# A change to a kernel

A Trainium2 kernel in raw Bass. Each change is traced through the code before it is run; then its result is given, and at the end why.

## The inputs

From the reference program:

~~~python
D_MODEL = 1024
BATCH = 1
SEQ = 256
DEPTH = 2
N_META = 16
DEEPNORM_ALPHA = (2 * DEPTH) ** 0.25
DEEPNORM_BETA = (8 * DEPTH) ** -0.25
LN_EPS = 1e-5
RG_WIDTH = 1344
RG_BLOCKS = 8
RG_BLOCK_W = RG_WIDTH // RG_BLOCKS
RG_CONV_W = 4
RG_C = 8.0
GLA_HEADS = 4
GLA_DK = D_MODEL // 2 // GLA_HEADS
GLA_DV = D_MODEL // GLA_HEADS
GLA_QK = GLA_HEADS * GLA_DK
GLA_VD = GLA_HEADS * GLA_DV
GLA_RANK = 16
GLA_TAU = 16.0
GLA_CHUNK = 64
GLA_PAD = (-N_META) % GLA_CHUNK
D_FF = 3584
N_EXPERTS = 8
TOP_K = 2
N_REC = (DEPTH + 1) // 2
N_GLA = DEPTH // 2
DEPTH_2 = 1
CHUNK = 64
Q_BLOCK = 128
EPS = 1e-6
MLA_HEADS = 8
MLA_NOPE = 64
MLA_ROPE = 32
MLA_QK = MLA_NOPE + MLA_ROPE
MLA_V = 64
MLA_Q_LORA = 384
MLA_KV_LORA = 256
ROPE_THETA = 10000.0
DIFF_HEADS = 4
DIFF_HEAD_DIM = 64
DIFF_V = 2 * DIFF_HEAD_DIM
REL_BUCKETS = 32
REL_MAX_DIST = 128
MIX_WIDTH = MLA_HEADS * MLA_V + DIFF_HEADS * DIFF_V
IN_WIDTH = sum(IN_WIDTHS)
IN_SPLITS = np.cumsum(IN_WIDTHS)[:-1].tolist()
N_GROUPS = 4
def setup_inputs(seed=0):
    out = dict(first_inputs(seed))
    for name, value in second_inputs(seed + 1).items():
        if name != "x":
            out[name + "_2"] = value
    return out
def setup_inputs(seed=0):
    import zlib
    import numpy as np
    out = dict(_drawn_inputs(seed))
    spreads = {}
    factors = {'rg_b_gates': 8.0,
     'gla_b_gate': 3.771,
     'gla_norm_g': 8.0,
     'b_ada_2': 2.726,
     'norm1_g_2': 6.603,
     'mla_cq_g_2': 8.0,
     'mla_ckv_g_2': 8.0,
     'mla_q_g_2': 8.0,
     'mla_k_g_2': 8.0,
     'diff_q_g_2': 8.0,
     'diff_k_g_2': 8.0,
     'lambda_q1_2': 8.0,
     'lambda_k1_2': 7.549,
     'lambda_q2_2': 8.0,
     'lambda_k2_2': 5.703,
     'diff_subln_g_2': 4.345,
     'norm2_g_2': 2.77,
     'b_rg_2': 7.099,
     'b_re_2': 8.0}
    for name, (base, spread) in spreads.items():
        noise = np.random.default_rng([zlib.crc32(name.encode()), seed]).standard_normal(out[name].shape)
        drawn = base * np.exp(spread * noise) if base else spread * noise
        out[name] = __import__('jax').numpy.asarray(drawn.astype(out[name].dtype))
    for name, factor in factors.items():
        out[name] = (out[name] * factor).astype(out[name].dtype)
    return out
~~~

## The kernel

This version passes the check below. Parts that the changes do not touch are left out, as marked.

~~~python
from contextlib import ExitStack
import math
import numpy as np
import concourse.bass as bass
from concourse import mybir
F32 = mybir.dt.float32
F32R = mybir.dt.float32r
I32 = mybir.dt.int32
U32 = mybir.dt.uint32
ALU = mybir.AluOpType
ACT = mybir.ActivationFunctionType
AX = mybir.AxisListType
ALPHA = (2 * 2) ** 0.25
LN_EPS = 1e-5
RMS_EPS = 1e-6
# ... lines 16 to 21 stand in the diff
         (8, 24), (12, 25), (16, 26), (23, 27), (32, 28), (46, 29), (64, 30), (91, 31)]
TILES = [(2, 16, 0), (0, 128, 16), (1, 128, 144)]
XTILES = [(0, 128, 16), (1, 128, 144)]
QTILES = [(0, 128, 0), (1, 128, 128)]
C_ID, C_CM, C_SM, C_AM, C_IF, C_UP, C_IO, C_END = 0, 128, 256, 528, 912, 928, 1056, 1312
# ... lines 27 to 40 left out
class Sig:
    counting = True
    def __init__(self, sem):
        self.s, self.n, self.value = sem, 0, {}
    def up(self, *keys, by=1):
        self.n += by
        for key in keys:
            self.value[key] = self.n
        return by
    def label(self, key):
        self.value[key] = self.n
    def at(self, *key):
        return 1 if Sig.counting else self.value[key]
class Banks:
    def __init__(self, ps):
        self.ps, self.of = ps, {}
        self.again()
    def again(self):
        self.turn, self.back = 0, [()] * 8
    def take(self, e, *key):
        while self.back[self.turn] is None:
            self.turn = (self.turn + 1) % 8
        i = self.turn
        self.turn = (i + 1) % 8
        for sig, *mark in self.back[i]:
            e.wait_ge(sig.s, sig.at(*mark))
        self.back[i] = None
        assert not Sig.counting or key not in self.of, key
        self.of[key] = i
        return self.ps[i]
    def give(self, key, *backs):
        self.back[self.of[key]] = backs
    def __call__(self, *key):
        return self.ps[self.of[key]]
class Count:
    def __getattr__(self, name):
        return self.step
    def step(self, *args, **more):
# ... lines 79 to 83 left out
class Stream:
    def __init__(self, raw, hi, lo, pe):
        self.raw, self.hi, self.lo, self.pe = raw, hi, lo, pe
        self.chunks, self.split, self.index, self.stop = [], [], {}, None
    def add(self, key, rows, n, pieces, split=True, zero=False):
        i = len(self.chunks)
        if split:
            self.split.append(i)
# ... lines 92 to 98 stand in the diff
    sem = lambda name: ctx.enter_context(nc.semaphore(name))
    sb = lambda name, shape, dt=F32: ctx.enter_context(nc.sbuf_tensor(name, shape, dt))
    pe, act, dve, pool = (Sig(sem(f"s_{n}_done")) for n in ("pe", "act", "dve", "pool"))
    bank = Banks([ctx.enter_context(nc.psum_tensor(f"ps{i}", [128, 512], F32)) for i in range(8)])
    landed = {n: Sig(sem(f"s_{n}_in")) for n in (
        "ident", "x", "vec", "row", "cst", "ln0", "ln1", "ln2", "ln3", "rw1", "rw2", "wgu", "bgr", "ngb", "pos0", "pos1",
# ... lines 105 to 112 stand in the diff
    st = sb("st", [128, 8, 2, 6])
    mv = sb("mv", [128, 3, 2])
    rs = sb("rs", [128, 2, 32])
# ... lines 116 to 119 left out
    gates = sb("gates", [128, 2, 16])
    masks = sb("masks", [128, 2, 16])
    gw = sb("gw", [128, 2, 64])
    gi = sb("gi", [128, 2, 8], U32)
    colA = sb("colA", [128, 128])
    colB = sb("colB", [128, 18])
# ... lines 126 to 134 stand in the diff
    def by_blocks(w, j, p):
        return lambda s: [(s.rearrange("p (i n) -> p i n", i=2), w[2 * p * j:2 * p * j + 2 * p, :].rearrange("(i p) n -> p i n", p=p))]
# ... lines 137 to 140 left out
        for _ in range(n):
            j = next(n_ada)
            M.add(("ada", j), 128, CW, by_rows(w_ada, 256 * j, 8, 256), split=False)
    def gate_pieces(j):
        def pieces(s):
            v = s.rearrange("p (g k n) -> p g k n", g=2, k=3)
            a, b = wgt[:, 2 * j].rearrange("g c n -> c g n"), wgt[:, 2 * j + 1].rearrange("g c n -> c g n")
            return [(v[0:112, :, 0, 0:168], a[0:112]), (v[0:56, :, 1, 0:168], a[112:168]),
                    (v[56:112, :, 1, 168:336], b[0:56]), (v[0:112, :, 2, 168:336], b[56:168])]
# ... lines 150 to 174 left out
    for nm, o in (("gv", 1024), ("gr", 2048)):
# ... lines 176 to 181 left out
    def moe_order(ne, F):
        if F > 512:
            return [(x, e_) for e_ in range(ne) for x in "ud"]
        return [("u", 0)] + [y for e_ in range(ne) for y in [("u", e_ + 1)] * (e_ + 1 < ne) + [("d", e_)]]
    def plan_moe(S, key, ne, F, f):
        for what, e_ in moe_order(ne, F):
# ... lines 188 to 196 left out
    f1 = lambda e_: (d["moe_w_in"][0, e_][:, 0:3584], d["moe_w_in"][0, e_][:, 3584:7168], d["moe_w_out"][0, e_])
    f2 = lambda e_: (d["w_gate_2"][0, e_], d["w_up_2"][0, e_], d["w_down_2"][0, e_])
# ... lines 199 to 206 left out
    for j in range(5, 8):
        M.add(("wi", j), 128, CW, by_rows(w_i2, 256 * j, 8, 256))
# ... lines 209 to 215 stand in the diff
            self.S = Stream([Sig(sem(f"s_{key}_raw{i}_in")) for i in range(NRAW)], Sig(sem(f"s_{key}_hi")),
                            Sig(sem(f"s_{key}_lo")), self.pe)
            plan_moe(self.S, key, ne, F, f)
            self.bank = Banks(bank.ps)
        def again(self):
            self.S.again()
# ... lines 222 to 232 stand in the diff
        phase_ctx[0].close()
        phase_ctx[0] = ExitStack()
        at[0] += 1
    def ph(name, shape, dt=F32):
        return phase_ctx[0].enter_context(nc.sbuf_tensor(f"{name}_{at[0]}", shape, dt))
    vT = ph("vT", [112, 12, 8])
    sp = ph("sp", [112, 6, 12])
# ... lines 240 to 244 left out
    I = ph("I", [112, 12, T])
# ... lines 246 to 270 left out
    def moe_tiles(F):
        return dict(hh=ph("hh", [128, 2, 1024], F32R), hl=ph("hl", [128, 2, 1024], F32R),
                    ah=ph("ah", [128, max(F // 128, 8), 128], F32R), al=ph("al", [128, max(F // 128, 8), 128], F32R),
                    sg=ph("sg", [128, 2, 512]), sel=ph("sel", [128, 2, 2, 128], F32R),
                    selT=ph("selT", [128, 4 if F == 512 else 3, 2, 128], F32R), gs=ph("gs", [128, 4]),
                    yh=ph("yh", [128, 1024], F32R), yl=ph("yl", [128, 1024], F32R),
                    y=ph("y", [128, 2, 1024]), rk=ph("rk", [128, 2, 16]), one=ph("one", [128, 128]), cnt=ph("cnt", [128, 2]))
    w1 = moe_tiles(3584)
# ... lines 279 to 288 left out
    hn = sb("hn", [128, 2, 1024])
# ... lines 290 to 306 left out
    rk16 = ph("rk16", [128, 2, 8])
# ... lines 308 to 316 stand in the diff
    def mm3(e, o, lh, ll, rh, rl, start, stop):
# ... lines 318 to 320 left out
    def weights(e, S, key):
        i = S.index[key]
        _, rows, n, _, s, _ = S.chunks[i]
        if s is None:
            e.wait_ge(S.raw[i % NRAW].s, S.raw[i % NRAW].at(i))
            return raw[0:rows, i % NRAW, 0:n]
        e.wait_ge(S.lo.s, S.lo.at(s))
        return whi[0:rows, s % NSPL, 0:n], wlo[0:rows, s % NSPL, 0:n]
    def used(S, key):
# ... lines 330 to 334 left out
        _, rows, n, _, _, _ = S.chunks[i]
# ... lines 336 to 343 left out
        _, rows, n, _, _, _ = S.chunks[i]
# ... lines 345 to 369 left out
    def act_turn(e, key, tiles, nk, hi, gain=None, shift=None, tmp=None):
# ... lines 371 to 390 left out
    def dve_turn(e, key, tiles, nk, hi, lo, gain=None, shift=None, tmp=None):
# ... lines 392 to 404 left out
                e.scalar_tensor_tensor(ol, p, gain(k), oh.bitcast(F32), ALU.mult, ALU.subtract).then_inc(dve.s, dve.up((key, "lo", k)))
            else:
                e.tensor_tensor(ol, x, oh.bitcast(F32), ALU.subtract).then_inc(dve.s, dve.up((key, "lo", k)))
# ... lines 408 to 413 left out
        for _ in range(3):
# ... lines 415 to 421 left out
        for key in keys:
# ... lines 423 to 464 left out
    def dve_ln(e, key, tiles, ready, s, n_split, sums=True):
# ... lines 466 to 474 left out
        for t, n, _ in tiles:
# ... lines 476 to 478 left out
        for t, n, _ in tiles:
# ... lines 480 to 485 left out
        for _ in range(n_split):
            split_lo(e, M, s)
            s += 1
        for t, n, _ in tiles:
# ... lines 490 to 497 left out
        sig = landed[f"ln{i}"]
# ... lines 499 to 504 left out
        for t, n, _ in tiles:
# ... lines 506 to 508 left out
        for t, n, _ in tiles:
# ... lines 510 to 527 left out
        sig = landed["vec"]
        for o, n, s in ((0, 4, d["rg_conv_w"][0]), (4, 1, d["rg_conv_b"]), (5, 2, d["rg_b_gates"][0]), (7, 1, d["rg_lambda"])):
            e.dma_start(vec[o:o + n, :], s).then_inc(sig.s, sig.up(("all",), by=16))
        sig = landed["row"]
# ... lines 532 to 607 left out
        e.tensor_scalar(sp[:, 5, :], sp[:, 5, :], 4.0, None, ALU.mult).then_inc(dve.s, dve.up(("sp",)))
# ... lines 609 to 705 left out
        for _ in range(2):
# ... lines 707 to 725 left out
        for _ in range(2):
# ... lines 727 to 771 left out
        for _ in range(2):
# ... lines 773 to 879 left out
    on = vt
# ... lines 881 to 900 left out
    def pe_chan(e, key, j, first=None):
# ... lines 902 to 909 left out
    def pe_tokm(e, key, j, tiles, n, tx=None):
# ... lines 911 to 919 left out
    def pe_rows_out(e, key, acc, tiles, tx, between=(None,) * 4):
# ... lines 921 to 949 left out
        for hh in range(4):
# ... lines 951 to 1015 left out
        for _ in range(2):
# ... lines 1017 to 1023 left out
        e.activation(fl(E1), fl(lg), ACT.Exp, scale=1.0 / 16).then_inc(act.s, act.up(("E1",)))
        e.activation(fl(E2), fl(lg), ACT.Exp, scale=-1.0 / 16).then_inc(act.s, act.up(("E2",)))
        e.activation(fl(E3), fl(bb), ACT.Exp, scale=1.0 / 16).then_inc(act.s, act.up(("E3",)))
        e.wait_ge(dve.s, dve.at("dec2"))
        e.activation(fl(E4), fl(lg), ACT.Exp, scale=1.0 / 16).then_inc(act.s, act.up(("E4",)))
# ... lines 1029 to 1035 left out
        for key, tiles, dst, f in (("gv", TILES, vt, ACT.Copy), ("gr", XTILES, rt, ACT.Silu)):
# ... lines 1037 to 1045 left out
        for _ in range(2):
# ... lines 1047 to 1053 left out
        for _ in range(2):
# ... lines 1055 to 1065 left out
        for _ in range(2):
# ... lines 1067 to 1071 left out
        for hh in range(4):
# ... lines 1073 to 1079 left out
        for hh in range(4):
            e.tensor_tensor_scan(bb[:, hh, :], cst[:, C_SM:C_SM + T], lg[:, hh, :], 0.0, ALU.mult, ALU.add).then_inc(dve.s, dve.up())
        e.wait_ge(dve.s, dve.n)
        for hh in range(4):
# ... lines 1084 to 1088 left out
        for hh in range(4):
# ... lines 1090 to 1131 left out
                        e.tensor_copy(o, a).then_inc(dve.s, dve.up(("S", ch, pr)))
# ... lines 1133 to 1156 left out
        for _ in range(2):
# ... lines 1158 to 1175 left out
    PARTS = [("h", 0), ("l", 0), ("h", 1), ("l", 1)]
    def pe_moe_ranks(e, C, w, ne):
        p = C.bank.take(e, "rank", ne)
        up = cst[:, C_UP:C_UP + 128]
        e.matmul(p[:, 0:ne], up, masks[:, 0, 0:ne], start=True, stop=True)
        e.matmul(p[:, 16:16 + ne], up, masks[:, 1, 0:ne], start=True, stop=False)
        e.matmul(p[:, 16:16 + ne], w["one"][:, :], masks[:, 0, 0:ne], start=False, stop=True)
# ... lines 1183 to 1195 stand in the diff
        Y = {(t, q): bk.take(e, key, "Y", t, q) for t in range(2) for q in range(2)}
        steps = gather_steps(F)
        def choose_sel(x):
            sel = w["sel"][:, x % 2]
            p = bk.take(e, key, "sel", x)
            e.wait_ge(C.dve.s, C.dve.at(key, "sel", x))
            for t in range(2):
                e.transpose(p[:, 128 * t:128 * t + 128], sel[:, t, :].bitcast(F32), idn)
            for t in range(2):
                ins = e.matmul(p[:, 256:257], sel[:, t, :].bitcast(F32), gates[:, t, x:x + 1], start=t == 0, stop=t == 1)
            ins.then_inc(C.pe.s, C.pe.up((key, "sel", x)))
            bk.give((key, "sel", x), (C.act, key, "gs", x))
        def part(x, i):
            hl, q = PARTS[i]
            src, sel = w["hh" if hl == "h" else "hl"], w["sel"][:, x % 2]
# ... lines 1211 to 1225 left out
        def turn(x, j):
            n = nj * x + j
            p = bk.take(e, key, "turn", x, j)
            e.wait_ge(C.dve.s, C.dve.at(key, "mul", x, j))
            for i in range(4):
                ins = e.transpose(p[:, 128 * i:128 * i + 128], w["sg"][:, n % 2, 128 * i:128 * i + 128], idn)
            ins.then_inc(C.pe.s, C.pe.up((key, "turn", x, j)))
            bk.give((key, "turn", x, j), (C.dve, key, "act", x, j))
        def scatter(x, t):
            if t == 0:
                e.wait_ge(C.dve.s, C.dve.at(key, "yl", x, 1))
            for q in range(2):
                for n in ("yh", "yl"):
                    ins = e.matmul(Y[t, q][:, :], w["selT"][:, x % ns, t, :], w[n][:, 512 * q:512 * q + 512],
                                   start=(x == 0 and n == "yh"), stop=(x == ne - 1 and n == "yl"))
            ins.then_inc(C.pe.s, C.pe.up((key, "scat", x, t)))
# ... lines 1242 to 1311 left out
    def act_moe(e, C, key, ne, F, w, s, extra=None):
        ne, nf, nj, nb, ns = moe_shape(ne, F)
        S, bk = C.S, C.bank
        steps = gather_steps(F)
        def choose_sel(x):
            p = bk(key, "sel", x)
            e.wait_ge(C.pe.s, C.pe.at(key, "sel", x))
            if x >= ns:
                e.wait_ge(C.pe.s, C.pe.at(key, "scat", x - ns, 1))
            e.activation(w["selT"][:, x % ns].rearrange("p t n -> p (t n)"), p[:, 0:256], ACT.Copy).then_inc(C.act.s, C.act.up())
            if x >= ns:
                e.wait_ge(C.dve.s, C.dve.at(key, "yl", x - ns, 1))
            e.activation(w["gs"][:, x % ns:x % ns + 1], p[:, 256:257], ACT.Copy).then_inc(C.act.s, C.act.up((key, "gs", x)))
        def part(x, i):
            hl, q = PARTS[i]
            if hl == "l" and nb == 2:
                return
            u = 128 * (x % 2)
            e.wait_ge(C.pe.s, C.pe.at(key, "part", x, i))
            e.activation((xh if hl == "h" else xl)[:, 4 * q:4 * q + 4, u:u + 128],
                         bk(key, "part", x, i)[:, :].rearrange("p (k n) -> p k n", k=4), ACT.Copy).then_inc(
                             C.act.s, C.act.up((key, "part", x, i)))
# ... lines 1334 to 1341 left out
        def turn(x, j):
            o = nf * (x % nb) + 4 * j
            e.wait_ge(C.pe.s, C.pe.at(key, "turn", x, j))
            if x >= nb:
                e.wait_ge(C.pe.s, C.pe.at(key, "D", x - nb))
            e.activation(w["ah"][:, o:o + 4, :].rearrange("p k n -> p (k n)"), bk(key, "turn", x, j)[:, :], ACT.Copy).then_inc(
                C.act.s, C.act.up((key, "ah", x, j)))
# ... lines 1349 to 1402 left out
    def dve_moe(e, C, key, ne, F, w, s, r=0, into=None, extra=None):
        ne, nf, nj, nb, ns = moe_shape(ne, F)
        S, bk = C.S, C.bank
        steps = gather_steps(F)
        def choose(x):
            if x >= ne:
                return
            if x >= 2:
                e.wait_ge(C.pe.s, C.pe.at(key, "part", x - 2, 3))
            for t in range(2):
                e.tensor_scalar(w["sel"][:, x % 2, t, :], cst[:, C_IO + 128 * r:C_IO + 128 * r + 128], w["rk"][:, t, x:x + 1],
                                masks[:, t, x:x + 1], ALU.is_equal, ALU.mult).then_inc(C.dve.s, C.dve.up((key, "sel", x)))
        def part(x, i):
            hl, q = PARTS[i]
            if hl == "h" or nb == 1:
                return
            u = 128 * (x % 2)
            e.wait_ge(C.pe.s, C.pe.at(key, "part", x, i))
            e.tensor_copy(xl[:, 4 * q:4 * q + 4, u:u + 128], bk(key, "part", x, i)[:, :].rearrange("p (k n) -> p k n", k=4)).then_inc(
                C.dve.s, C.dve.up((key, "part", x, i)))
# ... lines 1423 to 1428 left out
        def turn(x, j):
            o = nf * (x % nb) + 4 * j
            e.wait_ge(C.act.s, C.act.at(key, "ah", x, j))
            oh, ol = (w[n][:, o:o + 4, :].rearrange("p k n -> p (k n)") for n in ("ah", "al"))
            e.tensor_tensor(ol, bk(key, "turn", x, j)[:, :], oh.bitcast(F32), ALU.subtract).then_inc(C.dve.s, C.dve.up((key, "act", x, j)))
# ... lines 1434 to 1461 left out
                        e.scalar_tensor_tensor(w["yl"][:, o], bk(key, "D", x, q)[:, :], gs, w["yh"][:, o].bitcast(F32),
                                               ALU.mult, ALU.subtract).then_inc(C.dve.s, C.dve.up((key, "yl", x, q)))
# ... lines 1464 to 1499 left out
    def wait_every(e, C, mark):
        for sig in (C.pe, C.act, C.dve):
            e.wait_ge(sig.s, sig.at(mark))
    def moe_again(e, C, key, ne, F, w, flag, engine, into=None):
        wait_every(e, main, "round_" + key)
        e.wait_ge(pool.s, pool.at("round_" + key))
        with e.If(e.value_load(flag[0:1, 0:1], min_val=0, max_val=1) != 0):
# ... lines 1507 to 1516 left out
            elif engine == "dve":
                for s in range(NSPL):
                    split_lo(e, C.S, s)
# ... lines 1520 to 1534 stand in the diff
        for t, _, cc in QTILES:
            for k in range(8):
                if t == 0:
                    e.wait_ge(dve.s, dve.at(tx, "lo", k))
                ins = mm3(e, p[:, 32 * t:32 * t + n], xh[:, k, cc:cc + 128], xl[:, k, cc:cc + 128], rwh[:, k, 0:n], rwl[:, k, 0:n],
                          k == 0, k == 7)
        ins.then_inc(pe.s, pe.up((key, "logits")))
        bank.give((key, "logits"), (dve, key, "logits"))
    logits = lambda key, n: bank(key, "logits")[:, 0:64].rearrange("p (t n) -> p t n", t=2)[:, :, 0:n]
# ... lines 1544 to 1561 left out
    def dve_top2_gates(e, key, n):
# ... lines 1563 to 1569 left out
        e.tensor_tensor(masks[:, :, 0:n], masks[:, :, 0:n], gw[:, :, 16:16 + n], ALU.add).then_inc(dve.s, dve.up((key, "masks")))
# ... lines 1571 to 1574 left out
        e.tensor_tensor(gates[:, :, 0:n], gates[:, :, 0:n], gw[:, :, 0:n], ALU.add).then_inc(dve.s, dve.up((key, "gates")))
    bcast = lambda nm: d[nm].partition_broadcast(128)
    def pe_route1(e):
        pe_router(e, "m1", 8, "rw1", "x4")
        e.wait_ge(dve.s, dve.at("m1", "one"))
        e.wait_ge(dve.s, dve.at("m1", "masks"))
        pe_moe_ranks(e, main, w1, 8)
        e.wait_ge(dve.s, dve.at("m1", "gates"))
        e.wait_ge(dve.s, dve.at("m1", "hl"))
# ... lines 1584 to 1601 stand in the diff
            e.wait_ge(s.s, s.at("end_gla"))
        for t in range(2):
            sig = landed[f"pos{t}"]
            e.dma_start(pi[:, t:t + 1], d["positions_2"][0, 128 * t:128 * t + 128].rearrange("(p a) -> p a", a=1)).then_inc(
                sig.s, sig.up(("all",), by=16))
        e.dma_start(pkb, bcast("positions_2")).then_inc(landed["posr"].s, landed["posr"].up(("all",), by=16))
# ... lines 1608 to 1612 left out
        for nm in ("pos0", "pos1", "posr", "relb"):
            e.wait_ge(landed[nm].s, landed[nm].at("all"))
        e.tensor_copy(pf[:, :], pi[:, :]).then_inc(dve.s, dve.up(("pf",)))
        for dst, src in ((i2, pkb), (j2, pi)):
# ... lines 1617 to 1629 left out
        for i, (_, bk) in enumerate(STEPS):
# ... lines 1631 to 1633 left out
    def pool_rel(e):
        e.wait_ge(landed["relb"].s, landed["relb"].at("all"))
        e.wait_ge(dve.s, dve.at("dl"))
        for hh in range(4):
            e.wait_ge(pool.s, pool.n)
            e.tensor_scalar(bias[:, hh, :], cst[:, C_AM:C_AM + 384], rb[:, 60 + hh:61 + hh], None, ALU.add).then_inc(pool.s, pool.up())
            for i, (th, _) in enumerate(STEPS):
                e.wait_ge(pool.s, pool.n)
                e.tensor_scalar(stp[:, :], rel[:, :], float(th), dl[:, i, hh:hh + 1], ALU.is_ge, ALU.mult).then_inc(pool.s, pool.up())
                e.wait_ge(pool.s, pool.n)
# ... lines 1644 to 1649 stand in the diff
    vv = pj[:, :, 0:512]
    k4 = [kk[:, t, :].rearrange("p (h n) -> p h n", n=96) for t in range(2)]
# ... lines 1652 to 1672 left out
    def pool_mid(e):
        pool_ln(e, 3, (dve, "dl"))
        sig = landed["small"]
# ... lines 1676 to 1690 left out
        e.tensor_scalar(hn[:, 1, :], h[:, 1, :], rs[:, 1, 1:2], None, ALU.mult).then_inc(dve.s, dve.up((key, "hn")))
    def act_tokm(e, key, j, tiles, s, dst, f=ACT.Copy):
        for t, n, _ in tiles:
# ... lines 1694 to 1776 left out
        bk = [bank.take(e, "values", B, t) for t in range(2)]
# ... lines 1778 to 1855 left out
        for t, _, cc in QTILES:
# ... lines 1857 to 2056 left out
    def dve_mid(e):
# ... lines 2058 to 2155 left out
                e.tensor_tensor(pj[:, t, a], bank("wo", t, q)[:, :], g1t[:, a], ALU.mult).then_inc(dve.s, dve.up(("gated", t, q)))
# ... lines 2157 to 2161 left out
        for t in range(2):
            e.wait_ge(dve.s, dve.n)
            e.tensor_tensor(hn[:, t, :], hn[:, t, :], gain2, ALU.mult).then_inc(dve.s, dve.up())
            e.wait_ge(dve.s, dve.n)
            e.tensor_tensor(hn[:, t, :], hn[:, t, :], shift2, ALU.add).then_inc(dve.s, dve.up())
# ... lines 2167 to 2172 stand in the diff
        for s in (pe, act, dve):
            e.wait_ge(s.s, s.at("end_mid"))
        sig = landed["br"]
        e.dma_start(br[:, 0:4], bcast("b_rg_2")).then_inc(sig.s, sig.up(by=16))
        e.dma_start(br[:, 4:20], bcast("b_re_2")).then_inc(sig.s, sig.up(("all",), by=16))
        pool.label(("round_m2",))
    def pe_route2(e):
        pe_router(e, "m2", 20, "rw2", "x7")
        e.wait_ge(dve.s, dve.at("m2", "one"))
        e.wait_ge(dve.s, dve.at("m2", "masks"))
        pe_moe_ranks(e, main, w2, 16)
        e.wait_ge(dve.s, dve.at("m2", "gates"))
        e.wait_ge(dve.s, dve.at("m2", "hl"))
# ... lines 2186 to 2192 stand in the diff
                act.s, act.up(("group",)))
        act_top2(e, "m2")
    def dve_route2(e):
        e.wait_ge(pe.s, pe.at("end_mid"))
# ... lines 2197 to 2203 stand in the diff
            dve.s, dve.up(("m2", "logits")))
# ... lines 2205 to 2215 left out
        for t in range(2):
            e.tensor_scalar(gm[:, t, :].rearrange("p (g n) -> p g n", n=4), groups, tw[:, t, 8:9], None, ALU.is_equal).then_inc(
# ... lines 2218 to 2225 left out
        dve_top2(e, "m2", 20, 16)
# ... lines 2227 to 2242 stand in the diff
            e.wait_ge(dve.s, dve.n)
            e.tensor_tensor(y2[:, t, :], y2[:, t, :], g2t[:, :], ALU.mult).then_inc(dve.s, dve.up())
            e.wait_ge(dve.s, dve.n)
            e.tensor_tensor(h[:, t, :], h[:, t, :], y2[:, t, :], ALU.add).then_inc(dve.s, dve.up(("result", t)))
    def sp_out(e):
        sig = landed["out"]
        for t in range(2):
            e.wait_ge(dve.s, dve.at("result", t))
            e.dma_start(out[0, 128 * t:128 * t + 128, :], h[:, t, :]).then_inc(sig.s, sig.up(("all",), by=16))
        e.wait_ge(sig.s, sig.at("all"))
    def sp_program(e):
        sp_setup(e)
# ... lines 2255 to 2261 stand in the diff
        pe_rg(e)
# ... lines 2263 to 2265 left out
        pe_moe(e, main, "m1", 8, 3584, w1)
        pe.label(("round_m1",))
# ... lines 2268 to 2276 stand in the diff
        s = act_rg(e)
# ... lines 2278 to 2280 left out
        act_moe(e, main, "m1", 8, 3584, w1, s)
# ... lines 2282 to 2292 stand in the diff
        s = dve_rg(e)
# ... lines 2294 to 2296 left out
        dve_moe(e, main, "m1", 8, 3584, w1, s, 0, h, dve_rel)
# ... lines 2298 to 2308 stand in the diff
        pool_ffn_before(e)
# ... lines 2310 to 2312 left out
        pool_rel(e)
# ... lines 2314 to 2320 stand in the diff
        program_(count)
    Sig.counting = False
    for sig in (pe, act, dve, pool, *landed.values()):
# ... lines 2324 to 2329 stand in the diff
        block = ctx.enter_context(nc.Block())
# ... lines 2331 to 2369 left out
~~~

## The check

Each version is built for the chip and then run in the instruction-level simulator with its race detector on. The run must end, and the outputs must be finite and agree with the reference within bounds. A version can fail by a data race, a semaphore race, a deadlock, NaN or inf, wrong values, a read of memory that it has not written, or a refusal by the build. The simulator fills memory that was never written with NaN and refuses most reads of bytes that still belong to an earlier tile. The race detector takes semaphore waits and drains, with what follows from them, as order. Queue order serves between TensorE's matmuls and transposes, except in the row-tile case below; on another engine it does not order a compute instruction's write after an earlier compute instruction's read, whatever the distance. It also counts as data races, when nothing orders them, two engines on one PSUM bank and 32-partition quadrant, reads included; two matmuls from different row tiles of one tiling mode into one bank and quadrant; and two Pool instructions in which different Q7 cores both read or both write the same 16 partitions, the cores being counted from each operand's start partition. A wait on an engine's compute instruction covers its earlier compute instructions. Most reads of SBUF or PSUM bytes last written under another tensor's name are refused, padding included.

## Change 1, to the kernel above

~~~diff
--- before.py
+++ after.py
@@ -16,6 +16,7 @@
 T = 272
 CW = 2048
 NRAW, NSPL = 4, 3
+NRING, CAP = 13, 64
 LAMBDA_INIT = 0.8 - 0.6 * math.exp(-0.3 * 0)
 STEPS = [(-90, 14), (-63, 13), (-45, 12), (-31, 11), (-22, 10), (-15, 9), (-11, 8), (-7, 7), (-6, 6), (-5, 5),
          (-4, 4), (-3, 3), (-2, 2), (-1, 1), (0, 0), (1, 17), (2, 18), (3, 19), (4, 20), (5, 21), (6, 22), (7, 23),
@@ -92,7 +93,7 @@
         self.index[key] = i
         self.chunks.append((key, rows, n, pieces, len(self.split) - 1 if split else None, zero))
     def again(self):
-        for sig in (*self.raw, self.hi, self.lo):
+        for sig in (*self.raw, *((self.hi, self.lo) if self.hi is not None else ())):
             sig.n = 0
 def build(nc, d, out):
     ctx = ExitStack()
@@ -105,8 +106,17 @@
         "posr", "relb", "small", "br", "out")}
     M = Stream([Sig(sem(f"s_raw{i}_in")) for i in range(NRAW)], Sig(sem("s_hi")), Sig(sem("s_lo")), pe)
     cst = sb("cst", [128, C_END])
-    xh = sb("xh", [128, 8, T], F32R)
-    xl = sb("xl", [128, 8, T], F32R)
+    with ExitStack() as own:
+        right = lambda name, shape, dt=F32: own.enter_context(nc.sbuf_tensor(name, shape, dt, side="right"))
+        xh = right("xh", [128, 8, T], F32R)
+        xl = right("xl", [128, 8, T], F32R)
+        raw = right("raw", [128, NRAW, CW])
+        whi = right("whi", [128, NSPL, CW], F32R)
+        wlo = right("wlo", [128, NSPL, CW], F32R)
+    right = lambda name, shape, dt=F32: ctx.enter_context(nc.sbuf_tensor(name, shape, dt, side="right"))
+    xg = right("xg", [128, 8, T])
+    xslot = right("xslot", [128, 8 * T])
+    ring = right("ring", [128, NRAW + 2 * NSPL, CW])
     h = sb("h", [128, 3, 1024])
     lnt = sb("lnt", [128, 2048])
     lng, lnb = lnt[:, 0:1024], lnt[:, 1024:2048]
@@ -126,9 +136,6 @@
     modc = sb("modc", [128, 48])
     row1 = sb("row1", [1, 512])
     flags = sb("flags", [128, 2], I32)
-    raw = sb("raw", [128, NRAW, CW], F32)
-    whi = sb("whi", [128, NSPL, CW], F32R)
-    wlo = sb("wlo", [128, NSPL, CW], F32R)
     idn = cst[:, C_ID:C_ID + 128]
     def by_rows(w, o, m, n):
         return lambda s: [(s.rearrange("p (k n) -> p k n", k=m), w[:, o:o + n].rearrange("(k p) n -> p k n", p=128))]
@@ -209,7 +216,15 @@
     M.add(("wi", 8), 128, 8 * 160, by_rows(w_i2, 2048, 8, 160))
     for j in range(4):
         M.add(("wo", j), 128, CW, by_blocks(d["w_o_2"][0], j, 128))
-    plan_moe(M, "m2", 16, 512, f2)
+    def plan_pairs(S, key):
+        rows_of = lambda w, j, m: (lambda s: [(s.rearrange("p (k n) -> p k n", k=m), w.rearrange("(p k) n -> p k n", p=128)[:, j * m:j * m + m, :])])
+        for what, x in moe_order(8, 512):
+            for nm, n in (("g", "w_gate_2"), ("u", "w_up_2")) if what == "u" else (("d", "w_down_2"),):
+                for j in range(2):
+                    for u in range(2):
+                        S.add((key, x, nm, j, u), 128, CW, rows_of(d[n][0, 2 * x + u], j, 2 if nm == "d" else 4), split=False)
+    R2 = Stream([Sig(sem(f"s_ring{i}_in")) for i in range(NRING)], None, None, pe)
+    plan_pairs(R2, "m2")
     class Again:
         def __init__(self, key, ne, F, f):
             self.pe, self.act, self.dve = (Sig(sem(f"s_{key}_{n}_done")) for n in ("pe", "act", "dve"))
@@ -222,11 +237,21 @@
             self.bank.again()
             for sig in (self.pe, self.act, self.dve):
                 sig.n = 0
+    class Again2(Again):
+        def __init__(self, keys):
+            self.pe, self.act, self.dve = (Sig(sem(f"s_m2_{n}_done")) for n in ("pe", "act", "dve"))
+            self.S = Stream([Sig(sem(f"s_m2_ring{i}_in")) for i in range(NRING)], None, None, self.pe)
+            for key in keys:
+                plan_pairs(self.S, key)
+            self.bank = Banks(bank.ps)
     class Main:
         pass
     main = Main()
     main.pe, main.act, main.dve, main.S, main.bank = pe, act, dve, M, bank
-    again1, again2 = Again("m1", 8, 3584, f1), Again("m2", 16, 512, f2)
+    second = Main()
+    second.pe, second.act, second.dve, second.S, second.bank = pe, act, dve, R2, bank
+    ROUNDS2 = ("m2b", "m2c", "m2d")
+    again1, again2 = Again("m1", 8, 3584, f1), Again2(ROUNDS2)
     at = [0]
     phase_ctx = [ExitStack()]
     def phase():
@@ -308,9 +333,13 @@
     pe2 = ph("pe2", [128, 2])
     ssum = ph("ssum", [128, 4, 2, 2, 4])
     phase()
-    w2 = moe_tiles(512)
+    w2 = dict(hh=ph("hh", [128, 2, 8, 128], F32R), hl=ph("hl", [128, 2, 8, 128], F32R), ah=ph("ah", [128, 2, 4, 128]),
+              sg=ph("sg", [128, 2, 512]), sel=ph("sel", [128, 2, 2, 128], F32R), selT=ph("selT", [128, 3, 2, 128], F32R),
+              gs=ph("gs", [128, 3]), yh=ph("yh", [128, 1024], F32R), yl=ph("yl", [128, 1024], F32R), y=ph("y", [128, 2, 1024]),
+              rk=ph("rk", [128, 2, 16]), one=ph("one", [128, 128]), cnt=ph("cnt", [128, 2]))
+    more = ph("more", [128, 2, CW])
     br = ph("br", [128, 20])
-    g2t = ph("g2t", [128, 1024])
+    g2t = lnt[:, 0:1024]
     big = ph("big", [128, 2, 24])
     gm = ph("gm", [128, 2, 16], I32)
     phase_ctx[0].close()
@@ -1183,13 +1212,13 @@
         e.matmul(p[:, 32:32 + ne], w["one"][:, :], masks[:, 0, 0:ne], start=True, stop=False)
         e.matmul(p[:, 32:32 + ne], w["one"][:, :], masks[:, 1, 0:ne], start=False, stop=True).then_inc(C.pe.s, C.pe.up(("rank", ne)))
         C.bank.give(("rank", ne), (dve, "flag", ne))
-    def dve_moe_ranks(e, w, ne, flag):
+    def dve_moe_ranks(e, w, ne, flag, cap):
         p = bank("rank", ne)
         e.wait_ge(pe.s, pe.at("rank", ne))
         e.tensor_copy(w["rk"][:, :, 0:ne], p[:, 0:32].rearrange("p (t n) -> p t n", t=2)[:, :, 0:ne]).then_inc(dve.s, dve.up())
         e.tensor_reduce(w["cnt"][:, 0:1], p[:, 32:32 + ne], AX.X, ALU.max).then_inc(dve.s, dve.up())
         e.wait_ge(dve.s, dve.n)
-        e.tensor_scalar(flag, w["cnt"][:, 0:1], 128.0, None, ALU.is_gt).then_inc(dve.s, dve.up(("flag", ne)))
+        e.tensor_scalar(flag, w["cnt"][:, 0:1], float(cap), None, ALU.is_gt).then_inc(dve.s, dve.up(("flag", ne)))
     def pe_moe(e, C, key, ne, F, w, extra=None):
         ne, nf, nj, nb, ns = moe_shape(ne, F)
         S, bk = C.S, C.bank
@@ -1520,15 +1549,14 @@
                 dve_moe(e, C, key, ne, F, w, NSPL, 1, into)
                 C.dve.label(("end",))
             wait_every(e, C, "end")
-    def act_moe_parts(e, key, w, src):
-        for t in range(2):
-            e.activation(w["hh"][:, t, :], src[:, t, :], ACT.Copy).then_inc(act.s, act.up((key, "hh", t)))
-    def dve_moe_parts(e, key, w, src):
-        e.memset(w["one"][:, :], 1.0).then_inc(dve.s, dve.up((key, "one")))
+    def act_moe_parts(e, key, hh, src):
+        for t in range(2):
+            e.activation(hh(t), src(t), ACT.Copy).then_inc(act.s, act.up((key, "hh", t)))
+    def dve_moe_parts(e, key, one, hh, hl, src):
+        e.memset(one[:, :], 1.0).then_inc(dve.s, dve.up((key, "one")))
         for t in range(2):
             e.wait_ge(act.s, act.at(key, "hh", t))
-            e.tensor_tensor(w["hl"][:, t, :], src[:, t, :], w["hh"][:, t, :].bitcast(F32), ALU.subtract).then_inc(
-                dve.s, dve.up((key, "hl")))
+            e.tensor_tensor(hl(t), src(t), hh(t).bitcast(F32), ALU.subtract).then_inc(dve.s, dve.up((key, "hl")))
     def pe_router(e, key, n, split, tx):
         p = bank.take(e, key, "logits")
         e.wait_ge(dve.s, dve.at(split))
@@ -1584,18 +1612,18 @@
     def act_route1(e):
         e.wait_ge(pe.s, pe.at("end_gla"))
         e.wait_ge(dve.s, dve.at("end_gla"))
-        act_moe_parts(e, "m1", w1, h)
+        act_moe_parts(e, "m1", lambda t: w1["hh"][:, t, :], lambda t: h[:, t, :])
         act_top2(e, "m1")
     def dve_route1(e):
         e.wait_ge(pe.s, pe.at("end_gla"))
         e.wait_ge(act.s, act.at("end_gla"))
         e.wait_ge(dve.s, dve.n)
-        dve_moe_parts(e, "m1", w1, h)
+        dve_moe_parts(e, "m1", w1["one"], lambda t: w1["hh"][:, t, :], lambda t: w1["hl"][:, t, :], lambda t: h[:, t, :])
         e.wait_ge(pe.s, pe.at("m1", "logits"))
         e.tensor_copy(gw[:, :, 0:8], logits("m1", 8)).then_inc(dve.s, dve.up(("m1", "logits")))
         dve_top2(e, "m1", 0, 8)
         dve_top2_gates(e, "m1", 8)
-        dve_moe_ranks(e, w1, 8, flags[:, 0:1])
+        dve_moe_ranks(e, w1, 8, flags[:, 0:1], 128)
         e.wait_ge(dve.s, dve.n)
     def pool_route1(e):
         for s in (pe, act, dve):
@@ -1644,6 +1672,246 @@
                 e.tensor_tensor(bias[:, hh, :], bias[:, hh, :], stp[:, :], ALU.add).then_inc(pool.s, pool.up())
         pool.label(("bias",))
         pool.label(("round_m1",))
+    last_lo = [(M.lo, M.chunks[M.index["wo", i]][4]) for i in range(4)]
+    last_use = [(pe, "used", M.index["wo", i]) for i in range(4)]
+    raw_of = lambda i: ring[:, 2 * NSPL + M.index["wo", i] % NRAW, :]
+    hi_of = lambda i: ring[:, NSPL + M.chunks[M.index["wo", i]][4] % NSPL, :]
+    lo_of = lambda i: ring[:, M.chunks[M.index["wo", i]][4] % NSPL, :]
+    SLOTS = ([(raw_of(i), (last_lo[i],)) for i in range(4)] + [(f(i), (last_use[i],)) for i in (1, 2, 3) for f in (hi_of, lo_of)]
+             + [(more[:, i, :], ((pe, "end_mid"), (act, "end_mid"), (dve, "end_mid"))) for i in range(2)]
+             + [(xslot[:, 0:CW], ((pe, "m2", "logits"),))])
+    def load_ring(e, C):
+        for i, (_, _, _, pieces, _, _) in enumerate(C.S.chunks):
+            slot, before = SLOTS[i % NRING]
+            if i >= NRING:
+                e.wait_ge(C.pe.s, C.pe.at("ring", i - NRING))
+            elif C is second:
+                for sig, *mark in before:
+                    e.wait_ge(sig.s, sig.at(*mark))
+            for dst, src in pieces(slot):
+                e.dma_start(dst, src).then_inc(C.S.raw[i % NRING].s, C.S.raw[i % NRING].up((i,), by=16))
+    def pair_weights(e, C, key, x, nm, j, m):
+        both = []
+        for u in range(2):
+            i = C.S.index[key, x, nm, j, u]
+            e.wait_ge(C.S.raw[i % NRING].s, C.S.raw[i % NRING].at(i))
+            both.append(SLOTS[i % NRING][0].rearrange("p (k n) -> p k n", k=m))
+        return both
+    def pair_used(C, key, x, nm, j):
+        return [("ring", C.S.index[key, x, nm, j, u]) for u in range(2)]
+    NP = 8
+    def pe_pairs(e, C, key, w, extra=None):
+        bk = C.bank
+        Y = {(t, q): bk.take(e, key, "Y", t, q) for t in range(2) for q in range(2)}
+        def choose_sel(x):
+            sel = w["sel"][:, x % 2]
+            p = bk.take(e, key, "sel", x)
+            e.wait_ge(C.dve.s, C.dve.at(key, "sel", x))
+            for t in range(2):
+                e.transpose(p[:, 128 * t:128 * t + 128], sel[:, t, :].bitcast(F32), idn)
+            for t in range(2):
+                for u in range(2):
+                    ins = e.matmul(p[64 * u:64 * u + 64, 256:257], sel[:, t, 64 * u:64 * u + 64].bitcast(F32),
+                                   gates[:, t, 2 * x + u:2 * x + u + 1], start=t == 0, stop=t == 1)
+            ins.then_inc(C.pe.s, C.pe.up((key, "sel", x)))
+            bk.give((key, "sel", x), (C.act, key, "gs", x))
+        def part(x, q):
+            sel = w["sel"][:, x % 2]
+            p = bk.take(e, key, "part", x, q)
+            for k in range(4):
+                for t in range(2):
+                    e.matmul(p[:, 128 * k:128 * k + 128], w["hh"][:, t, 4 * q + k, :], sel[:, t, :], start=t == 0, stop=False)
+                    ins = e.matmul(p[:, 128 * k:128 * k + 128], w["hl"][:, t, 4 * q + k, :], sel[:, t, :], start=False, stop=t == 1)
+            ins.then_inc(C.pe.s, C.pe.up((key, "part", x, q)))
+            bk.give((key, "part", x, q), (C.act, key, "part", x, q))
+        def turn(x):
+            p = bk.take(e, key, "turn", x)
+            e.wait_ge(C.dve.s, C.dve.at(key, "mul", x))
+            for i in range(4):
+                ins = e.transpose(p[:, 128 * i:128 * i + 128], w["sg"][:, x % 2, :].rearrange("p (j i) -> p i j", i=4)[:, i, :], idn)
+            ins.then_inc(C.pe.s, C.pe.up((key, "turn", x)))
+            bk.give((key, "turn", x), (C.act, key, "ah", x))
+        def scatter(x):
+            e.wait_ge(C.dve.s, C.dve.at(key, "yl", x, 1))
+            for t in range(2):
+                for q in range(2):
+                    for n in ("yh", "yl"):
+                        ins = e.matmul(Y[t, q][:, :], w["selT"][:, x % 3, t, :], w[n][:, 512 * q:512 * q + 512],
+                                       start=(x == 0 and n == "yh"), stop=(x == NP - 1 and n == "yl"))
+            ins.then_inc(C.pe.s, C.pe.up((key, "scat", x)))
+        def up(x, before):
+            e.wait_ge(C.act.s, C.act.at(key, "part", x, 1))
+            u = 128 * (x % 2)
+            step = 0
+            for nm in "gu":
+                p = bk.take(e, key, nm, x)
+                for kh in range(2):
+                    both = pair_weights(e, C, key, x, nm, kh, 4)
+                    for k in range(4):
+                        kk_ = 4 * kh + k
+                        for v in range(2):
+                            ins = e.matmul(p[64 * v:64 * v + 64, :], xg[:, kk_, u + 64 * v:u + 64 * v + 64], both[v][:, k, :],
+                                           start=kk_ == 0, stop=kk_ == 7)
+                    ins.then_inc(C.pe.s, C.pe.up(*pair_used(C, key, x, nm, kh), (key, nm, x)))
+                    step += 1
+                    if step == 1 and x + 1 < NP:
+                        choose_sel(x + 1)
+                    if step == 2 and before >= 0:
+                        scatter(before)
+                    if step in (2, 3) and x + 1 < NP:
+                        part(x + 1, step - 2)
+                    if extra is not None:
+                        extra(e, x, step)
+                bk.give((key, nm, x), (C.act, key, "silu", x) if nm == "g" else (C.dve, key, "mul", x))
+        def down(x):
+            D = [bk.take(e, key, "D", x, q) for q in range(2)]
+            for j in range(2):
+                if j == 0:
+                    e.wait_ge(C.act.s, C.act.at(key, "ah", x))
+                both = pair_weights(e, C, key, x, "d", j, 2)
+                for i in range(2):
+                    f = 2 * j + i
+                    for q in range(2):
+                        for v in range(2):
+                            ins = e.matmul(D[q][64 * v:64 * v + 64, :], w["ah"][:, x % 2, f, 64 * v:64 * v + 64],
+                                           both[v][:, i, 512 * q:512 * q + 512], start=f == 0, stop=f == 3)
+                ins.then_inc(C.pe.s, C.pe.up(*pair_used(C, key, x, "d", j), (key, "D", x)))
+                if j == 0 and x + 1 < NP:
+                    turn(x + 1)
+            for q in range(2):
+                bk.give((key, "D", x, q), (C.dve, key, "yl", x, q))
+        choose_sel(0)
+        part(0, 0)
+        part(0, 1)
+        up(0, -1)
+        turn(0)
+        for x in range(NP):
+            if x + 1 < NP:
+                up(x + 1, x - 1)
+            else:
+                scatter(x - 1)
+            down(x)
+        scatter(NP - 1)
+        for t, q in Y:
+            bk.give((key, "Y", t, q), (C.dve, key, "out"))
+    def act_pairs(e, C, key, w, extra=None):
+        bk = C.bank
+        def choose_sel(x):
+            p = bk(key, "sel", x)
+            e.wait_ge(C.pe.s, C.pe.at(key, "sel", x))
+            if x >= 3:
+                e.wait_ge(C.pe.s, C.pe.at(key, "scat", x - 3))
+                e.wait_ge(C.dve.s, C.dve.at(key, "yl", x - 3, 1))
+            e.activation(w["selT"][:, x % 3].rearrange("p t n -> p (t n)"), p[:, 0:256], ACT.Copy).then_inc(C.act.s, C.act.up())
+            e.activation(w["gs"][:, x % 3:x % 3 + 1], p[:, 256:257], ACT.Copy).then_inc(C.act.s, C.act.up((key, "gs", x)))
+        def part(x, q):
+            u = 128 * (x % 2)
+            e.wait_ge(C.pe.s, C.pe.at(key, "part", x, q))
+            e.activation(xg[:, 4 * q:4 * q + 4, u:u + 128], bk(key, "part", x, q)[:, :].rearrange("p (k n) -> p k n", k=4),
+                         ACT.Copy).then_inc(C.act.s, C.act.up((key, "part", x, q)))
+        def turn(x):
+            e.wait_ge(C.pe.s, C.pe.at(key, "turn", x))
+            if x >= 2:
+                e.wait_ge(C.pe.s, C.pe.at(key, "D", x - 2))
+            e.activation(w["ah"][:, x % 2].rearrange("p k n -> p (k n)"), bk(key, "turn", x)[:, :], ACT.Copy).then_inc(
+                C.act.s, C.act.up((key, "ah", x)))
+        def up(x):
+            for step in range(1, 5):
+                if step == 1 and x + 1 < NP:
+                    choose_sel(x + 1)
+                if step == 2:
+                    e.wait_ge(C.pe.s, C.pe.at(key, "g", x))
+                    if x >= 2:
+                        e.wait_ge(C.pe.s, C.pe.at(key, "turn", x - 2))
+                    e.activation(w["sg"][:, x % 2, :], bk(key, "g", x)[:, :], ACT.Silu).then_inc(C.act.s, C.act.up((key, "silu", x)))
+                if step in (2, 3) and x + 1 < NP:
+                    part(x + 1, step - 2)
+                if extra is not None:
+                    extra(e, x, step)
+        def down(x):
+            if x + 1 < NP:
+                turn(x + 1)
+            e.wait_ge(C.pe.s, C.pe.at(key, "D", x))
+            if x:
+                e.wait_ge(C.pe.s, C.pe.at(key, "scat", x - 1))
+            e.wait_ge(C.act.s, C.act.at(key, "gs", x))
+            for q in range(2):
+                e.activation(w["yh"][:, 512 * q:512 * q + 512], bk(key, "D", x, q)[:, :], ACT.Copy,
+                             scale=w["gs"][:, x % 3:x % 3 + 1]).then_inc(C.act.s, C.act.up((key, "yh", x, q)))
+        choose_sel(0)
+        part(0, 0)
+        part(0, 1)
+        up(0)
+        turn(0)
+        for x in range(NP):
+            if x + 1 < NP:
+                up(x + 1)
+            down(x)
+    def dve_pairs(e, C, key, w, r, extra=None):
+        bk = C.bank
+        def choose(x):
+            if x >= NP:
+                return
+            if x >= 2:
+                e.wait_ge(C.pe.s, C.pe.at(key, "part", x - 2, 1))
+            for t in range(2):
+                for u in range(2):
+                    e.tensor_scalar(w["sel"][:, x % 2, t, 64 * u:64 * u + 64], cst[:, C_IO + CAP * r:C_IO + CAP * r + CAP],
+                                    w["rk"][:, t, 2 * x + u:2 * x + u + 1], masks[:, t, 2 * x + u:2 * x + u + 1],
+                                    ALU.is_equal, ALU.mult).then_inc(C.dve.s, C.dve.up((key, "sel", x)))
+        def up(x):
+            for step in range(1, 5):
+                if step == 4:
+                    g = w["sg"][:, x % 2, :]
+                    e.wait_ge(C.act.s, C.act.at(key, "silu", x))
+                    e.wait_ge(C.pe.s, C.pe.at(key, "u", x))
+                    e.tensor_tensor(g, g, bk(key, "u", x)[:, :], ALU.mult).then_inc(C.dve.s, C.dve.up((key, "mul", x)))
+                if extra is not None:
+                    extra(e, x, step)
+            choose(x + 2)
+        def down(x):
+            for q in range(2):
+                o = slice(512 * q, 512 * q + 512)
+                e.wait_ge(C.act.s, C.act.at(key, "yh", x, q))
+                e.scalar_tensor_tensor(w["yl"][:, o], bk(key, "D", x, q)[:, :], w["gs"][:, x % 3:x % 3 + 1],
+                                       w["yh"][:, o].bitcast(F32), ALU.mult, ALU.subtract).then_inc(C.dve.s, C.dve.up((key, "yl", x, q)))
+        choose(0)
+        choose(1)
+        up(0)
+        for x in range(NP):
+            if x + 1 < NP:
+                up(x + 1)
+            down(x)
+        e.wait_ge(C.pe.s, C.pe.at(key, "scat", NP - 1))
+        for t in range(2):
+            for q in range(2):
+                o = w["y"][:, t, 512 * q:512 * q + 512]
+                p = bk(key, "Y", t, q)[:, :]
+                if r == 0:
+                    ins = e.tensor_copy(o, p)
+                else:
+                    ins = e.tensor_tensor(o, o, p, ALU.add)
+                ins.then_inc(C.dve.s, C.dve.up((key, "out")))
+    def pairs_again(e, engine):
+        C = again2
+        wait_every(e, main, "round_m2")
+        e.wait_ge(pool.s, pool.at("round_m2"))
+        with e.If(e.value_load(flags[0:1, 1:2], min_val=0, max_val=1) != 0):
+            if engine == "sp":
+                load_ring(e, C)
+            for r, key in enumerate(ROUNDS2):
+                if engine == "pe":
+                    pe_pairs(e, C, key, w2)
+                    C.pe.label(("end",))
+                elif engine == "act":
+                    act_pairs(e, C, key, w2)
+                    C.act.label(("end",))
+                elif engine == "dve":
+                    if r:
+                        e.wait_ge(C.dve.s, C.dve.n)
+                    dve_pairs(e, C, key, w2, r + 1)
+                    C.dve.label(("end",))
+            wait_every(e, C, "end")
     tmpT = sq.rearrange("p (a n) -> p a n", a=2)
     src_n = lambda t, k: hn[:, t, 128 * k:128 * k + 128]
     nlam = l2[:, 2:3]
@@ -2167,6 +2435,8 @@
         dve.label(("end_mid",))
         return s
     y2 = w2["y"]
+    hh2, hl2 = (lambda t: w2["hh"][:, t]), (lambda t: w2["hl"][:, t])
+    hn_cols = lambda t: hn[:, t, :].rearrange("p (j k) -> p k j", k=8)
     dg2 = [y2[:, 0, 512 * q:512 * q + 512].rearrange("p (a n) -> p a n", a=4) for q in range(2)]
     groups = cst[:, C_IO:C_IO + 4].unsqueeze(2).to_broadcast([128, 4, 4])
     def pool_route2(e):
@@ -2186,7 +2456,7 @@
     def act_route2(e):
         e.wait_ge(pe.s, pe.at("end_mid"))
         e.wait_ge(dve.s, dve.at("end_mid"))
-        act_moe_parts(e, "m2", w2, hn)
+        act_moe_parts(e, "m2", hh2, hn_cols)
         e.wait_ge(dve.s, dve.at("group"))
         for t in range(2):
             e.activation(tw[:, t, 10:14], gw[:, t, 0:4], ACT.Exp, bias=tw[:, t, 9:10], accum_out=tw[:, t, 14:15]).then_inc(
@@ -2197,7 +2467,7 @@
         e.wait_ge(act.s, act.at("end_mid"))
         e.wait_ge(dve.s, dve.n)
         e.memset(big[:, :, :], -3.0e38).then_inc(dve.s, dve.up())
-        dve_moe_parts(e, "m2", w2, hn)
+        dve_moe_parts(e, "m2", w2["one"], hh2, hl2, hn_cols)
         e.wait_ge(pe.s, pe.at("m2", "logits"))
         e.wait_ge(landed["br"].s, landed["br"].at("all"))
         e.tensor_tensor(gw[:, :, 0:20], logits("m2", 20), br[:, :].unsqueeze(1).to_broadcast([128, 2, 20]), ALU.add).then_inc(
@@ -2227,16 +2497,16 @@
         e.wait_ge(dve.s, dve.n)
         e.tensor_tensor(tw[:, :, 4:5], tw[:, :, 4:5], tw[:, :, 15:16], ALU.mult).then_inc(dve.s, dve.up())
         dve_top2_gates(e, "m2", 16)
-        dve_moe_ranks(e, w2, 16, flags[:, 1:2])
+        dve_moe_ranks(e, w2, 16, flags[:, 1:2], CAP)
         e.wait_ge(dve.s, dve.n)
     def pe_last_gate(e, x, step):
-        if (x, step) == (3, 4):
+        if (x, step) == (2, 4):
             pe_spread(e, "g2", w2["one"], dg2)
     def act_last_gate(e, x, step):
-        if (x, step) == (3, 4):
+        if (x, step) == (2, 4):
             act_spread(e, "g2", g2t)
     def dve_last_gate(e, x, step):
-        if (x, step) == (3, 4):
+        if (x, step) == (2, 4):
             dve_spread(e, "g2", modc[:, 40:48], dg2)
     def dve_out(e):
         for t in range(2):
@@ -2255,7 +2525,8 @@
         load_chunks(e, M, 0, first)
         moe_again(e, again1, "m1", 8, 3584, w1, flags[:, 0:1], "sp")
         load_chunks(e, M, first, len(M.chunks))
-        moe_again(e, again2, "m2", 16, 512, w2, flags[:, 1:2], "sp")
+        load_ring(e, second)
+        pairs_again(e, "sp")
         sp_out(e)
     def pe_program(e):
         pe_setup(e)
@@ -2268,9 +2539,9 @@
         moe_again(e, again1, "m1", 8, 3584, w1, flags[:, 0:1], "pe")
         pe_mid(e)
         pe_route2(e)
-        pe_moe(e, main, "m2", 16, 512, w2, pe_last_gate)
+        pe_pairs(e, second, "m2", w2, pe_last_gate)
         pe.label(("round_m2",))
-        moe_again(e, again2, "m2", 16, 512, w2, flags[:, 1:2], "pe")
+        pairs_again(e, "pe")
     def act_program(e):
         M.stop = first_split
         act_setup(e)
@@ -2282,11 +2553,11 @@
         act.label(("round_m1",))
         moe_again(e, again1, "m1", 8, 3584, w1, flags[:, 0:1], "act")
         M.stop = len(M.split)
-        s = act_mid(e)
+        act_mid(e)
         act_route2(e)
-        act_moe(e, main, "m2", 16, 512, w2, s, act_last_gate)
+        act_pairs(e, second, "m2", w2, act_last_gate)
         act.label(("round_m2",))
-        moe_again(e, again2, "m2", 16, 512, w2, flags[:, 1:2], "act")
+        pairs_again(e, "act")
     def dve_program(e):
         M.stop = first_split
         dve_setup(e)
@@ -2298,11 +2569,11 @@
         dve.label(("round_m1",))
         moe_again(e, again1, "m1", 8, 3584, w1, flags[:, 0:1], "dve", h)
         M.stop = len(M.split)
-        s = dve_mid(e)
+        dve_mid(e)
         dve_route2(e)
-        dve_moe(e, main, "m2", 16, 512, w2, s, 0, None, dve_last_gate)
+        dve_pairs(e, second, "m2", w2, 0, dve_last_gate)
         dve.label(("round_m2",))
-        moe_again(e, again2, "m2", 16, 512, w2, flags[:, 1:2], "dve")
+        pairs_again(e, "dve")
         dve_out(e)
     def pool_program(e):
         pool_setup(e)
@@ -2314,7 +2585,7 @@
         moe_again(e, again1, "m1", 8, 3584, w1, flags[:, 0:1], "pool")
         pool_mid(e)
         pool_route2(e)
-        moe_again(e, again2, "m2", 16, 512, w2, flags[:, 1:2], "pool")
+        pairs_again(e, "pool")
     Sig.counting = True
     count = Count()
     for program_ in (pe_program, act_program, dve_program, pool_program, sp_program):
@@ -2324,6 +2595,7 @@
         sig.n = 0
     bank.again()
     M.again()
+    R2.again()
     again1.again()
     again2.again()
     with ctx:
~~~

### Trace

1. Hunks in order.
- New `NRING, CAP = 13, 64`; `Stream.again` tolerates `hi is None`.
- `xh, xl, raw, whi, wlo` move to the right side in a closed stack; `xg, xslot, ring` are allocated there afterwards.
- `M` loses its m2 chunks; `plan_pairs`, `R2`, `Again2`, `second` and 26 ring semaphores are added.
- `w2` gets new shapes plus `more`; `g2t` becomes `lnt[:, 0:1024]`.
- The rank flag takes a cap; the parts helpers take lambdas.
- `SLOTS`, `load_ring`, `pe_pairs`, `act_pairs`, `dve_pairs` and `pairs_again` are new.
- The last gate moves to `(2, 4)`; the five programs call the new functions.

2. Does the overlay line up? In right-side order: xh 8704 B, xl 8704 B, raw 4*8192 = 32768, whi 24576, wlo 24576. The second set is 8704, 8704 and 10*8192 = 81920 = 32768+49152. Growing downward, the lowest part of `ring` is wlo (0..2), then whi (3..5), then raw (6..9). `lo_of` uses s%3, `hi_of` uses `NSPL + ...`, `raw_of` uses `2 * NSPL + ...`. The indices match. `xslot` has 2176 columns and 2048 are used.

3. Is a ring slot overwritten too early? Slots 0..3 wait `M.lo` of wo 0..3; the lo split subtracts hi, so it comes after the hi split of that raw slot. Four consecutive chunks give four distinct raw slots. Slots 4..9 wait `("used", index)` of wo 1, 2, 3, three distinct split slots; wo 0 shares wo 3's and is older. Slots 10 and 11 wait for three `end_mid` labels. Slot 12 waits `("m2", "logits")`, the printed router's last read of xl. The bodies of `used` and the split helpers are left out, so the key spelling rests on them.

4. Do reads find bytes written under the new name? Each ring slot is read only after `C.S.raw[...].at(i)`. `xg` columns 0..255 are written by ACT `part` for x=0 and x=1 before `up` waits `(key, "part", x, 1)`. The first xg write waits PE part(0,0), issued after the logits matmuls; PE matmuls complete in order, so xh is free.

5. Space: w1 holds 16384+28672+4096+2048+3072+16+8192+8192+128+512+8 = 71320 B. The w2 phase holds 8192*2+4096+4096+2048+3072+12+8192+8192+128+512+8+16384+80+192+128 = 63524 B. The smaller phase grew, so the peak does not move through it.

6. Layout: hh is `"p (j k) -> p k j"` with k=8, so xg partition j, plane k holds feature 8j+k. Gate/up weights use `"(p k) n -> p k n"`, row 8p+k, planes 4*kh+k. These agree. Down: row 4p+k, while `turn` takes `"p (j i) -> p i j"`, feature 4j+i, and f=2j+i selects the plane. These agree too.

7. Chunk order: `moe_order(8, 512)` gives u0, u1, d0, u2, d1, ..., u7, d6, d7. PE runs up0, up1, down0, up2, ..., up7, down6, down7. An up reads g kh 0, 1 then u kh 0, 1; chunks follow the same order. Each pair is 12 chunks; three rounds make 288. Chunk 13 waits `("ring", 0)`, raised at pair 0's first gate half, with chunks 0 and 1 already loaded. Chunk i+13 shares a semaphore with i and is issued only after PE consumed i, so two DMAs never fill one count together.

8. PSUM groups: in `up`, v=0 writes partitions 0..63 and v=1 writes 64..127. The Trainium skill's PSUM page says that `first_mm` clears the bank on the quadrants written, so the second start leaves the first group alone. The gate columns at 256 follow the transposes and clear bits, not data; `part` finishes each k group before the next start. All operands have K=128, one row tile. `xg`, `ring` and `ah` are plain F32 for the half-width outputs; F32R stays on 128-wide outputs, so the forced col_grp of float32r does not arise.

9. Can `take` run out of banks? Y holds 4. In `down` D holds 2 and `turn` 1, making 7. In `up`, g or u plus sel or part makes 6. The spread at (2,4) adds to 5; its body is left out, and `dg2` suggests two banks, making 7.

10. Does ACT `choose_sel(3)` in up(2) deadlock? It waits scat(0) and yl(0,1). PE up(2,0) does choose_sel(3) at step 1 and scatter(0) at step 2, with no take between. scatter(0) needs yl(0), which needs ACT yh(0) from down(0), before up(2) on ACT. Closed by `up(x + 1, x - 1)`. Middle trip x=4: choose_sel(5) waits scat(2), PE up(4,2) issues it. End: `scatter(x - 1)` runs scat(6) before down(7), whose yh waits for it; scat(7) follows.

11. Same-engine hazards. ACT rewrites gs[x%3] after its own yh(x-3) read: the wait on yl(x-3,1) covers it, since DVE waited yh(x-3,1). yh is rewritten after scat(x-1); yl inherits this through yh(x). sg waits turn(x-2), which waited mul(x-2). sel waits part(x-2,1). ah waits D(x-2). xg half x%2 is rewritten after PE part(x,q), issued in up(x-1), after up(x-2)'s reads. D banks: DVE reads bank q after ACT's yh(x,q), and the release is yl, so no bank meets two readers.

12. Between rounds, ACT's selT[0] write waits the new PE sel(0), queued after scat(7), which waited yl(7,1). DVE's sel(0) follows its wait on scat(7), and the in-place add to y follows `if r: e.wait_ge(C.dve.s, C.dve.n)`; the first extra round has `wait_every(e, main, "round_m2")`. Label `end` keeps the last round's value from the counting pass, which is the one needed.

13. Capacity: r = 0..3 reads `C_IO + 64 * r`, ending at C_IO+256 = C_END. The flag compares max count > 64, so ranks 64..255 are covered. m1 still uses 128.

14. Last gate: PE spreads after raising `("u", 2)`, DVE makes dg2 after mul(2), so no cycle appears. `g2t` lies in lnt; ACT writes it after `end_mid` of DVE, and lnt is the same tensor name. dg2 lies in y, overwritten only after scat(7). The spread bodies are hidden.

15. Legality: `tensor_tensor(g, g, PSUM)` and the yl operation have one PSUM input each. The strided sg transpose input is along the free dimension. DMA sides step partitions only in dim 0. Semaphores grow by about 20.

16. Correction to step 3: DVE's lo also reads whi; PE waits lo before using a weight, so `used` covers that read as well. Pool's work on mid buffers before `more` is loaded lies partly in omitted lines.

17. No printed line gives a fault. The riskiest access is the ring DMA over whi/wlo, closed by `last_use` and the matching indices; the remaining doubt is the hidden `used` key and the right-side placement. The forecast is a pass.

Verdict before the run: it passes the check (chance of passing: 80 in 100).

### Result

The version passed the check. It also gave the right result on a Trainium2 chip.

## Why change 1 passed

A near version failed with a data race:

~~~text
RaceCondition: Single-core race (core 0)
WRITE(ring) without proper synchronization with prior op READ(wlo) which is PE instruction #9132, but this WRITE is only synchronized with PE instructions through #9106. The current op is SDMA packets on HWDGE queue of SP (qSPDynamicHW) engines 0,1,2,3,4,5,6,7,8,9,10,11,12,13,14,15 (#473 on engine 0).
Prior Instruction I-18166 :  PE Matmult out=[dt.float32@ps3_set:[[512, 128], [1, 256]]] in=[dt.float32r@wlo_set+2048:[[6144, 128], [1, 256]], dt.float32r@xh_set+128:[[2176, 128], [1, 128]]] start_tensor_calc=False stop_tensor_calc=False tile_size=(128, 128) tile_position=(0, 0) 
[cut]
~~~

From that version to this one:

~~~diff
--- before.py
+++ after.py
@@ -1675,7 +1675,7 @@
     last_lo = [(M.lo, M.chunks[M.index["wo", i]][4]) for i in range(4)]
     last_use = [(pe, "used", M.index["wo", i]) for i in range(4)]
-    raw_of = lambda i: ring[:, M.index["wo", i] % NRAW, :]
-    hi_of = lambda i: ring[:, NRAW + M.chunks[M.index["wo", i]][4] % NSPL, :]
-    lo_of = lambda i: ring[:, NRAW + NSPL + M.chunks[M.index["wo", i]][4] % NSPL, :]
+    raw_of = lambda i: ring[:, 2 * NSPL + M.index["wo", i] % NRAW, :]
+    hi_of = lambda i: ring[:, NSPL + M.chunks[M.index["wo", i]][4] % NSPL, :]
+    lo_of = lambda i: ring[:, M.chunks[M.index["wo", i]][4] % NSPL, :]
     SLOTS = ([(raw_of(i), (last_lo[i],)) for i in range(4)] + [(f(i), (last_use[i],)) for i in (1, 2, 3) for f in (hi_of, lo_of)]
              + [(more[:, i, :], ((pe, "end_mid"), (act, "end_mid"), (dve, "end_mid"))) for i in range(2)]
~~~

The easiest place to break is the overlay. `raw`, `whi` and `wlo` are allocated in that order with `side="right"`, their stack closes, and `ring` takes the same 81920 bytes per partition. If the right side fills downward, ring slots 0 to 2 are `wlo`, 3 to 5 are `whi` and 6 to 9 are `raw`. `raw_of`, with `2 * NSPL + ...`, then lands on bytes whose last reader is the split. `last_lo` covers that reader. `hi_of` and `lo_of` land on split weights that PE reads, and `last_use` covers those.

The near version had `ring[:, M.index["wo", i] % NRAW, :]`, so its raw slots 0 to 3 were `wlo` 0 to 2 and `whi` 0. They were guarded only by `M.lo`, which says that the low part is ready, not that PE has used it. The message shows this: WRITE(ring) against READ(wlo) by PE #9132 at `wlo_set+2048`, which is slot 1, with PE ordered only through #9106. The write is likely the `raw_of` slot with ring index 1, because the message does not name the slot.

The deciding rule is that each load must wait for the last compute instruction that reads the physical bytes that it replaces. It comes from the code's `SLOTS` table together with the message.

The trace in hindsight. The forecast was right. Step 2 decided it, by matching the three index bases to the reused bytes, and step 3 paired each slot with its guard. Recounted: 71320 and 63524 bytes, 12 chunks per pair and 288 in three rounds, and 26 new ring semaphores less 6 removed, which is 20. The downward growth in step 2 was a guess about the allocator; the near version's message supports it. Steps 3 and 16 rested on the left-out body of `used`, steps 9 and 14 on the left-out spreads, and step 16 also on omitted Pool lines. The pass settles these for the checker, and the chip gave the right result as well.

To carry over. When a new buffer reuses the bytes of freed ones and its slots carry different guards, work out the physical order of the old buffers from the allocation side. Then check that each slot waits for the last reader of the bytes beneath it, since a "data ready" signal does not cover the consumer's read.
